# Retimed start and tail: earlier output-weight loads into two raw buffers, a new first fill table, reordered first-head and gate work

A Trainium2 kernel in raw Bass, reviewed for correctness before it was run.

## The reference

~~~python
import jax, jax.numpy as jnp
from jax import lax
import numpy as np
D_MODEL = 1024
BATCH = 1
SEQ = 1024
DEPTH = 2
N_MIXERS = 2
EPS = 1e-6
A_HEADS = 8
A_HEAD_DIM = D_MODEL // A_HEADS
A_KEY_DIM = A_HEADS * A_HEAD_DIM
A_VAL_DIM = A_HEADS * A_HEAD_DIM
A_QKV_DIM = 2 * A_KEY_DIM + A_VAL_DIM
A_IN_DIM = A_QKV_DIM + A_VAL_DIM + 2 * A_HEADS
CONV_WIDTH = 4
CHUNK = 64
B_HEADS = 8
B_HEAD_DIM = D_MODEL // B_HEADS
B_WIDTH = B_HEADS * B_HEAD_DIM
B_IN_DIM = 4 * B_WIDTH
Q_BLOCK = 128
N_A_LAYERS = (DEPTH + 1) // 2
N_B_LAYERS = DEPTH // 2
kernel_name = 'hybrid_gated_deltanet_stick_breaking'
def rmsnorm(x, w):
    xf = x.astype(jnp.float32)
    y = xf * lax.rsqrt(jnp.mean(xf * xf, axis=-1, keepdims=True) + EPS) * w.astype(jnp.float32)
    return y.astype(x.dtype)
def l2norm(x):
    xf = x.astype(jnp.float32)
    return xf * lax.rsqrt(jnp.sum(xf * xf, axis=-1, keepdims=True) + EPS)
def causal_depthwise_conv(x, w):
    K, C = w.shape
    return lax.conv_general_dilated(
        x, w[:, None, :].astype(x.dtype), window_strides=(1,), padding=[(K - 1, 0)],
        dimension_numbers=('NWC', 'WIO', 'NWC'), feature_group_count=C)
def chunk_gated_delta_rule(q, k, v, g, beta):
    Bsz, T, H, Dk = q.shape
    Dv = v.shape[-1]
    N = T // CHUNK
    def to_chunks(a):
        a = a.reshape((Bsz, N, CHUNK, H) + a.shape[3:])
        return jnp.moveaxis(a, 3, 2)
    q, k, v, g, beta = map(to_chunks, (q, k, v, g, beta))
    g = jnp.cumsum(g, axis=-1)
    idx = jnp.arange(CHUNK)
    causal = idx[:, None] >= idx[None, :]
    strict = idx[:, None] > idx[None, :]
    decay = jnp.exp(jnp.where(causal, g[..., :, None] - g[..., None, :], -jnp.inf))
    kb = k * beta[..., None]
    vb = v * beta[..., None]
    lower = jnp.where(strict, jnp.einsum('bnhik,bnhjk->bnhij', kb, k) * decay, 0.0)
    tri = lower + jnp.eye(CHUNK, dtype=jnp.float32)
    rhs = jnp.concatenate([vb, kb * jnp.exp(g)[..., None]], axis=-1)
    sol = lax.linalg.triangular_solve(tri, rhs, left_side=True, lower=True)
    u = sol[..., :Dv]
    w = sol[..., Dv:]
    attn_intra = jnp.einsum('bnhik,bnhjk->bnhij', q, k) * decay
    q_g = q * jnp.exp(g)[..., None]
    k_tail = k * jnp.exp(g[..., -1:] - g)[..., None]
    g_last = jnp.exp(g[..., -1])
    xs = tuple(jnp.moveaxis(a, 1, 0) for a in (u, w, attn_intra, q_g, k_tail, g_last))
    def step(S, inp):
        u_i, w_i, a_i, qg_i, kt_i, gl_i = inp
        v_new = u_i - jnp.einsum('bhck,bhkv->bhcv', w_i, S)
        o_i = jnp.einsum('bhck,bhkv->bhcv', qg_i, S) + jnp.einsum('bhij,bhjv->bhiv', a_i, v_new)
        S = S * gl_i[..., None, None] + jnp.einsum('bhck,bhcv->bhkv', kt_i, v_new)
        return S, o_i
    S0 = jnp.zeros((Bsz, H, Dk, Dv), jnp.float32)
    _, o = lax.scan(step, S0, xs)
    return o.transpose(1, 0, 3, 2, 4).reshape(Bsz, T, H, Dv)
def gated_deltanet_branch(h, w_in, conv_w, a_log, dt_bias, o_norm, w_out):
    Bsz, T, _ = h.shape
    proj = h @ w_in
    qkv, z, b_logit, a_logit = jnp.split(
        proj, [A_QKV_DIM, A_QKV_DIM + A_VAL_DIM, A_QKV_DIM + A_VAL_DIM + A_HEADS], axis=-1)
    qkv = jax.nn.silu(causal_depthwise_conv(qkv, conv_w))
    q, k, v = jnp.split(qkv, [A_KEY_DIM, 2 * A_KEY_DIM], axis=-1)
    q = l2norm(q.reshape(Bsz, T, A_HEADS, A_HEAD_DIM)) * (A_HEAD_DIM ** -0.5)
    k = l2norm(k.reshape(Bsz, T, A_HEADS, A_HEAD_DIM))
    v = v.reshape(Bsz, T, A_HEADS, A_HEAD_DIM).astype(jnp.float32)
    beta = jax.nn.sigmoid(b_logit.astype(jnp.float32))
    g = -jnp.exp(a_log.astype(jnp.float32)) * jax.nn.softplus(
        a_logit.astype(jnp.float32) + dt_bias.astype(jnp.float32))
    o = chunk_gated_delta_rule(q, k, v, g, beta)
    o = rmsnorm(o, o_norm) * jax.nn.silu(z.reshape(Bsz, T, A_HEADS, A_HEAD_DIM).astype(jnp.float32))
    return o.reshape(Bsz, T, A_VAL_DIM).astype(h.dtype) @ w_out
def stick_breaking_branch(h, w_in, w_out):
    Bsz, T, _ = h.shape
    proj = h @ w_in
    q, k, v, gate = jnp.split(proj, 4, axis=-1)
    def heads(t):
        return t.reshape(Bsz, T, B_HEADS, B_HEAD_DIM).transpose(0, 2, 1, 3)
    q, k, v = heads(q), heads(k), heads(v)
    nb = T // Q_BLOCK
    q_blocks = q.reshape(Bsz, B_HEADS, nb, Q_BLOCK, B_HEAD_DIM).transpose(2, 0, 1, 3, 4)
    key_pos = jnp.arange(T)
    scale = B_HEAD_DIM ** -0.5
    def block(args):
        q_blk, start = args
        qpos = start + jnp.arange(Q_BLOCK)
        mask = key_pos[None, :] < qpos[:, None]
        z = jnp.einsum('bhqd,bhsd->bhqs', q_blk, k).astype(jnp.float32) * scale
        log_1m = jnp.where(mask, jax.nn.log_sigmoid(-z), 0.0)
        tail = lax.cumsum(log_1m, axis=3, reverse=True) - log_1m
        A = jnp.where(mask, jnp.exp(jax.nn.log_sigmoid(z) + tail), 0.0)
        return jnp.einsum('bhqs,bhsd->bhqd', A.astype(v.dtype), v)
    o = lax.map(block, (q_blocks, jnp.arange(nb) * Q_BLOCK))
    o = o.transpose(1, 0, 3, 2, 4).reshape(Bsz, T, B_WIDTH)
    return (o * jax.nn.silu(gate)) @ w_out
def setup_inputs(seed: int = 0) -> dict:
    key = jax.random.key(seed)
    ks = jax.random.split(key, 14)
    f32 = jnp.float32
    x = jax.random.normal(ks[0], (BATCH, SEQ, D_MODEL), f32)
    norm_w = 1.0 + 0.02 * jax.random.normal(ks[1], (DEPTH, D_MODEL), f32)
    a_w_in = jax.random.normal(ks[2], (N_A_LAYERS, D_MODEL, A_IN_DIM), f32) * D_MODEL ** -0.5
    a_conv_w = jax.random.normal(ks[3], (N_A_LAYERS, CONV_WIDTH, A_QKV_DIM), f32) * CONV_WIDTH ** -0.5
    a_a_log = jnp.log(jax.random.uniform(ks[4], (N_A_LAYERS, A_HEADS), f32, 1.0, 16.0))
    dt = jnp.exp(jax.random.uniform(ks[5], (N_A_LAYERS, A_HEADS), f32, np.log(1e-3), np.log(1e-1)))
    a_dt_bias = dt + jnp.log(-jnp.expm1(-dt))
    a_o_norm = 1.0 + 0.02 * jax.random.normal(ks[6], (N_A_LAYERS, A_HEAD_DIM), f32)
    a_w_out = jax.random.normal(ks[7], (N_A_LAYERS, A_VAL_DIM, D_MODEL), f32) * A_VAL_DIM ** -0.5
    b_w_in = jax.random.normal(ks[8], (N_B_LAYERS, D_MODEL, B_IN_DIM), f32) * D_MODEL ** -0.5
    b_w_out = jax.random.normal(ks[9], (N_B_LAYERS, B_WIDTH, D_MODEL), f32) * B_WIDTH ** -0.5
    final_norm_w = 1.0 + 0.02 * jax.random.normal(ks[10], (D_MODEL,), f32)
    return {'x': x, 'norm_w': norm_w, 'a_w_in': a_w_in, 'a_conv_w': a_conv_w, 'a_a_log': a_a_log,
            'a_dt_bias': a_dt_bias, 'a_o_norm': a_o_norm, 'a_w_out': a_w_out,
            'b_w_in': b_w_in, 'b_w_out': b_w_out, 'final_norm_w': final_norm_w}
def reference(x, norm_w, a_w_in, a_conv_w, a_a_log, a_dt_bias, a_o_norm, a_w_out, b_w_in, b_w_out, final_norm_w):
    h = x
    for i in range(DEPTH):
        u = rmsnorm(h, norm_w[i])
        j = i // N_MIXERS
        if i % N_MIXERS == 0:
            h = h + gated_deltanet_branch(u, a_w_in[j], a_conv_w[j], a_a_log[j], a_dt_bias[j],
                                          a_o_norm[j], a_w_out[j])
        else:
            h = h + stick_breaking_branch(u, b_w_in[j], b_w_out[j])
    return rmsnorm(h, final_norm_w)
_drawn_inputs = setup_inputs
def setup_inputs(seed=0):
    import zlib
    import numpy as np
    out = dict(_drawn_inputs(seed))
    spreads = {}
    factors = {}
    for name, (base, spread) in spreads.items():
        noise = np.random.default_rng([zlib.crc32(name.encode()), seed]).standard_normal(out[name].shape)
        drawn = base * np.exp(spread * noise) if base else spread * noise
        out[name] = __import__('jax').numpy.asarray(drawn.astype(out[name].dtype))
    for name, factor in factors.items():
        out[name] = (out[name] * factor).astype(out[name].dtype)
    return out
~~~

## The kernel before

This version passed the check below.

Parts that the change does not touch are left out, as marked.

~~~python
from contextlib import ExitStack
from math import log
import concourse.bass as bass
from concourse import mybir
ALU = mybir.AluOpType
ACT = mybir.ActivationFunctionType
F32 = mybir.dt.float32
F32R = mybir.dt.float32r
P = 128
D = 1024
T = 1024
KB = D // P
NC = T // P
H = 8
HALF = 512
MMS = 3 * KB
EPS = 1e-6
SMALL = 16
BLOCKS = P // SMALL
FIRST_LEVEL = 4
LEVELS = 4
SIDE = P // 2
BIG = 1e30
LN_EXP = "natural_log_exp_and_others"
SLOTS = 3 * NC
ROWS_AT = 7
LEVEL_AT = (None, 14, 17, 20)
TAPS_AT = {0: (8, 9), 1: (10, 11), 13: (0,), 14: (1, 2), 16: (3,), 17: (4, 5), 19: (6, 7)}
SLOT_FILL = (6, 9, 10, 8, 2, 8, 10, 11, 11, 11, 11, 11, 10, 8, 6, 6, 8, 6, 6, 8, 6, 6, 6, 8)
FILL_6 = (6, 9, 10, 8, 2, 8, 10, 9, 9, 9, 8, 8) + (6,) * 7 + (8, 6, 6, 6, 3)
FILL_7 = (10,) + (9,) * 23
HI_AT, LO_AT = (16, 4), (17, 13)
LO_AT_LAST = 5
EARLY = 6
HOME = 5
LATE_AT = {(6, 18): (6, 0), (7, 5): (6, 1), (7, 17): (7, 0)}
STEP_FILL = ((12, 23), (10, 15), (9, 13), (8, 11), (0, 15), (0, 12), (0, 2), (15, 23))
FIRST_FILL = 6
ORDER = ("p1", "p6", "p2", "p7", "p5", "p4", "p3")
SECOND_BANK = ("p6", "p7", "p4")
STARTS = ("p1", "p6", "p5")
BY_ACT, BY_DVE = ("p1", "p2"), ("p6", "p7", "p5", "p4", "p3")
PAIRS = 2 * H
RING = 4
class Signal:
    def __init__(self, handle, per, credit=0):
        self.handle, self.per, self.credit = handle, per, credit
    def wait(self, eng, rnd, n):
        eng.wait_ge(self.handle, (rnd + self.credit) * self.per + n)
def build(nc, x, norm_w, a_w_in, a_conv_w, a_a_log, a_dt_bias, a_o_norm, a_w_out,
          b_w_in, b_w_out, final_norm_w, out):
    V, A, G, PE = nc.vector, nc.scalar, nc.gpsimd, nc.tensor
    resid = nc.dram_tensor("resid", (2, KB, P, T), F32).ap()
    o_rows = nc.dram_tensor("o_rows", (EARLY, P, 2, T), F32).ap()
    b_rows = nc.dram_tensor("b_rows", (H - 1, P, 2, T), F32).ap()
# ... lines 56 to 61 left out
    with ExitStack() as ctx:
        def sb(name, shape, dt=F32, stack=ctx):
            return stack.enter_context(nc.sbuf_tensor(name, shape, dt))
        def sem(name):
            return ctx.enter_context(nc.semaphore(name))
        psum = ctx.enter_context(nc.psum_tensor("psum", [P, 8, HALF], F32))
# ... lines 68 to 78 left out
        home = sb("home", [P, HOME, T])
        w_raw = sb("w_raw", [P, 2, KB, P])
        w_hi = sb("w_hi", [P, 2, KB, P], F32R)
        w_lo = sb("w_lo", [P, 2, KB, P], F32R)
# ... lines 83 to 89 left out
        NORM_COL, ONORM_COL = 96, 120
# ... lines 91 to 246 left out
        INV_MM = 3 * LEVELS - 3
        INV_EV = 3 * LEVELS - 4
# ... lines 249 to 285 left out
        engines = 5
        def arrive(eng):
            eng.drain().then_inc(phase, 1)
        def all_arrived(eng, n):
            eng.wait_ge(phase, engines * n)
        B_COLS = (0, D, 3 * D, 2 * D)
        SEQ = ["gate"] + [(part, h) for h in range(2) for part in "qkv"]
        for t in range(H):
            SEQ += [("z", t)] + ([(part, t + 2) for part in "qkv"] if t + 2 < H else [])
        SEQ += [("early", cb) for cb in range(KB)] + [("last", i) for i in range(2)]
        TAIL = [("out", cb) for cb in range(KB)] + [("again", cb) for cb in range(2, KB)]
        SEQ += TAIL
        NUMBER = {key: n for n, key in enumerate(SEQ)}
        FIRST, FREED = {}, {}
        n_groups = 0
        for key in SEQ:
            FIRST[key] = n_groups
            n_groups += 8 if key[0] == "last" else 1 if key in TAIL[2:-1] else 2
            FREED[key] = n_groups
        FREED["last", 0] -= 4
        FREED["out", 0] += 1
        LAST_GROUP = FIRST["last", 0]
        def heads_of(key):
            return EARLY if key[0] == "early" else 2 if key[0] == "last" else KB
        def buffer(key):
            return (NUMBER[key] + (key in TAIL)) % 2
        def tiles(t, key):
            slot = buffer(key)
            if key[0] == "last":
                return t[:, slot].rearrange("p (k c) m -> p k (c m)", k=2)
            return t[:, slot, 0:heads_of(key)]
        def kept(t, cb):
            i = cb - 2
            return t[:, i // 2, i % 2 * 2:i % 2 * 2 + 2, :].rearrange("p b (c m) -> p (b c) m", m=P)
        def is_kept(key):
            return key in TAIL[2:]
        def raw_tiles(key):
            return w_raw_b[:, key[1] % 2] if is_kept(key) else tiles(w_raw, key)
        def hi_tiles(key):
            return kept(t_hi, key[1]) if is_kept(key) else tiles(w_hi, key)
        def lo_tiles(key):
            return kept(t_lo, key[1]) if is_kept(key) else tiles(w_lo, key)
        def load_w(eng, key, src):
            n = NUMBER[key]
            if key in TAIL[2:4]:
                eng.wait_ge(s_lo, FACTORS)
            elif n >= 2:
                eng.wait_ge(lo_done, n - 1)
            eng.dma_start(raw_tiles(key), src).then_inc(w_in[n % 2], 16)
        def split_hi(key):
            n = NUMBER[key]
            A.wait_ge(w_in[n % 2], (n // 2 + 1) * 16)
            if key in (("out", 0), ("out", 1)):
                A.wait_ge(pair_ready, FACTORS - (key == ("out", 0)))
            elif is_kept(key):
                A.wait_ge(pair_ready, FACTORS)
            elif n >= 2:
                A.wait_ge(proj_ready, FREED[SEQ[n - 2]])
            A.activation(hi_tiles(key), raw_tiles(key), ACT.Copy).then_inc(hi_done, 1)
        def split_lo(key):
            G.wait_ge(hi_done, NUMBER[key] + 1)
            G.tensor_tensor(lo_tiles(key), raw_tiles(key), hi_tiles(key).bitcast(F32),
                            ALU.subtract).then_inc(lo_done, 1)
        def after_next(key):
            return SEQ[NUMBER[key] + 2]
        BY_K = ("gate", ("early", 0), ("out", 0))
        def products(key, first, last):
            n, by_k, ks = NUMBER[key], key in BY_K, heads_of(key)
            for m in range(first, last):
                if by_k:
# ... lines 356 to 358 left out
                if m == 0:
                    PE.wait_ge(lo_done, n + 1)
                if k == 0 and part == 0 and n > 0:
                    PE.wait_ge(proj_taken, FIRST[key] + half - 1)
# ... lines 363 to 376 left out
                if k == ks - 1 and part == 2:
                    mm.then_inc(proj_ready, 1)
                elif key == ("z", H - 1) and half == 1 and part == 2:
                    mm.then_inc(u_free, 1)
        def last_group(i):
            half, cb, key = i // KB, i % KB, ("last", i % KB // 4)
            PE.wait_ge(lo_done, NUMBER[key] + 1)
            PE.wait_ge(proj_taken, LAST_GROUP + i - 1)
            PE.wait_ge(ol_lo, 3 + half)
            c = slice(cb % 4 * P, (cb % 4 + 1) * P)
            for k in range(2):
                for part in range(3):
                    mm = PE.matmul(psum[:, i % 2], tiles((w_hi, w_hi, w_lo)[part], key)[:, k, c],
                                   (u_hi, u_lo, u_hi)[part][:, EARLY + k, half * HALF:(half + 1) * HALF],
                                   start=k == 0 and part == 0, stop=k == 1 and part == 2)
            mm.then_inc(proj_ready, 1)
        GROUP = 3 * KB // 2
        PAIR = 7 * GROUP
        FACTORS = 4 + 7 * (PAIRS - 1)
# ... lines 396 to 447 left out
        LO_DVE = [(name, j) for name in ("p1", "p2", "b12", "p3", "p6") for j in range(KB // 2)]
        LO_POOL = [(name, j) for name in ("p5", "p7", "p4") for j in range(KB // 2)]
        HALF_KB = KB // 2
        T_ORDER = [("p5", j) for j in range(HALF_KB)] + [(name, j) for j in range(HALF_KB) for name in ("p7", "p6", "p4")]
        HI_ORDER = [(name, j) for name in ("p1", "p2") for j in range(HALF_KB)] + \
# ... lines 453 to 472 left out
        def pair_products(p, first, last):
            for m in range(first, last):
                g, j, part = m // GROUP, m % GROUP // 3, m % 3
                name, f = ORDER[g], first_of(p) + g
                if j == 0 and part == 0:
                    PE.wait_ge(s_lo, f + 1)
                    if name in ("p2", "p5"):
                        PE.wait_ge(pair_act, 2 * p + (3 if name == "p2" else 4))
                    elif name in ("p7", "p4", "p3"):
                        PE.wait_ge(pair_dve, 5 * p - 5 + {"p7": 1, "p4": 2, "p3": 3}[name])
                    elif p > 1:
                        PE.wait_ge(pair_dve, 5 * p - 5 - (1 if name == "p1" else 0))
                    else:
# ... lines 486 to 491 left out
                mm = PE.matmul(pair_bank(p, name), ring((w_hi, w_hi, w_lo)[part], f)[:, j],
                               right(*((u_hi, t_hi), (u_lo, t_lo), (u_hi, t_hi))[part], name, j),
                               start=name in STARTS and j == 0 and part == 0, stop=j == KB // 2 - 1 and part == 2,
                               skip_group_check=name not in STARTS)
                if j == KB // 2 - 1 and part == 2:
                    mm.then_inc(pair_ready, 1)
# ... lines 498 to 506 left out
        def tail_group(key):
            PE.wait_ge(lo_done, NUMBER["out", key[1]] + 1)
            PE.wait_ge(proj_taken, FIRST["out", 0] + (1, 3)[key[1] - 2] if key in TAIL[2:4] else FIRST[key] - 1)
            tail_products(key, FIRST[key], half_range(int(key[0] == "again")), range(KB)).then_inc(proj_ready, 1)
        SECOND_BANKS = (3, 5)
        OUT_AT = ((0, 1), (1, 3), (3, 5), (5, 6), (6, 7), (7, 7), (7, 7), (7, 7))
        SECOND_AT = {3: ((0, 2), (0, 0)), 4: ((2, 4), (0, 0)), 5: ((4, 6), (0, 1)), 6: ((6, 7), (1, 2)), 7: ((7, 7), (2, 4))}
        FIRST_HALVES = ((("out", 0), 1), (("out", 1), 1), (("out", 0), 0), (("out", 1), 0))
        def second_block(half, first, last):
            if first == 0 and last > 0:
                PE.wait_ge(lo_done, NUMBER["out", 1] + 1)
            for k in range(first, last):
                for part in range(3):
                    mm = PE.matmul(psum[:, SECOND_BANKS[half]], (w_hi, w_hi, w_lo)[part][:, buffer(("out", 1)), k],
                                   (u_hi, u_lo, u_hi)[part][:, k, half_range(half)],
                                   start=k == 0 and part == 0, stop=k == KB - 1 and part == 2)
            if first < last == KB:
                mm.then_inc(proj_ready, 1)
        QUARTERS = [slice(HALF + i * 2 * P, HALF + (i + 1) * 2 * P) for i in range(2)]
        FIN_BEHIND = {TAIL[9 + n]: n for n in range(4)}
        def in_all(fill):
            return [sum(fill[:s + 1]) for s in range(len(fill))]
        FILLS = {-1: ([(part, 1) for part in "qkv"], 0, [n * 3 // 4 for n in in_all(SLOT_FILL)])}
        for t in range(H - 2):
            FILLS[t] = ([("z", t)] + [(part, t + 2) for part in "qkv"], 0, in_all(SLOT_FILL))
        ENDING = [("z", H - 2), ("z", H - 1)] + [("early", cb) for cb in range(KB)]
        FILLS[H - 2] = (ENDING, 0, in_all(FILL_6))
        FILLS[H - 1] = (ENDING, sum(FILL_6), [sum(FILL_6) + n for n in in_all(FILL_7)])
        assert FILLS[H - 1][2][-1] == sum(6 * heads_of(key) for key in ENDING)
        def fill_range(t, s):
            blocks, begin, ends = FILLS[t]
            return blocks, ends[s - 1] if s else begin, ends[s]
        PACKED_AFTER = 4
        def fill(t, s, skip=0, stop=None):
            blocks, first, last = fill_range(t, s)
            if stop is not None:
                last = min(last, first + stop)
            first = min(last, first + skip)
# ... lines 545 to 572 left out
        STEP_AT = [sum(sum(STEP_FILL, ())[:n]) for n in range(2 * NC + 1)]
        class Fill:
            def __init__(self, run, unit):
                self.run, self.unit, self.done = run, unit, 0
            def to(self, products_before):
                while self.run is not None and self.done + self.unit <= products_before:
                    self.run(self.done // self.unit)
                    self.done += self.unit
        Q_BLOCKS = list(range(NC - 1, -1, -1))
        GROUPS = [(s, g) for s in range(NC) for g in range((Q_BLOCKS[s] + 4) // 4)]
# ... lines 583 to 590 left out
        ACT_HOME = (2, 5)
# ... lines 592 to 595 left out
        FIN_BANKS = (2, 4, 6, 2, 4, 6, 0, 2)
        gate_bank = banks(2).rearrange("p (n c) -> p n c", n=NC)
        CONSTS_A = 11 + 3 * LEVELS
        GATE_RAW = 5
        @block.sync
        def _(sp):
# ... lines 602 to 662 left out
            def load_pair(p):
                if p == 0:
                    sp.wait_ge(lo_done, NUMBER["last", 1] + 1)
                elif p == 1:
                    sp.wait_ge(ub_lo_dve, 1)
                else:
# ... lines 669 to 693 left out
                        sp.wait_ge(s_lo, first_of(PAIRS - 1))
                        load_w(sp, ("out", part_no), wbo_v[:, :, part_no * P:(part_no + 1) * P])
                    if (h, part_no) != (H - 2, 1):
                        store_b(h, part_no)
            sp.wait_ge(pair_ready, place(PAIRS - 1, "p5") + 1)
            for k in range(HALF_KB):
                load_b(k)
            sp.wait_ge(pair_ready, FACTORS)
            for k in range(HALF_KB, H - 2):
                load_b(k)
            store_b(H - 2, 1)
            load_b(H - 2)
            for key in TAIL[2:4]:
                load_w(sp, key, wbo_v[:, :, key[1] * P:(key[1] + 1) * P])
            arrive(sp)
            sc_ready.wait(sp, H - 1, NC)
            for k in (0, 1):
                sp.dma_start(xT(k), resid[1, k]).then_inc(x_in[k], 16)
            all_arrived(sp, 2)
            for k in range(2, KB):
                sp.dma_start(xT(k), resid[1, k]).then_inc(x_in[k], 16)
            for key in TAIL[4:KB]:
                load_w(sp, key, wbo_v[:, :, key[1] * P:(key[1] + 1) * P])
                if key == TAIL[5]:
                    sp.dma_start(fin_w[:, :], final_norm_w.rearrange("(a n) -> a n", a=1).broadcast_to((P, D))
                                 ).then_inc(fin_in, 16)
            for n in range(NC):
                sp.wait_ge(fin_done, n + 1)
                sp.dma_start(out_v[n], fin_o[:, n % 4]).then_inc(out_done[n % 4], 16)
            for i in range(4):
                sp.wait_ge(out_done[i], 16 * (NC // 4))
        @block.gpsimd
        def _(pool):
            def select(view, base, channel, pattern, op, fill, n):
                pool.wait_ge(consts, n)
                G.affine_select(out=view, in_=view, compare_op=op, fill=fill, base=base,
                                pattern=pattern, channel_multiplier=channel).then_inc(consts, 1)
            G.memset(ident[:, :], 0.0).then_inc(consts, 1)
# ... lines 732 to 814 left out
            split_lo(("v", 0))
            pool.wait_ge(gate_dve, GATE_RAW + 1)
            for n in range(2):
                decay_sums(0, n)
# ... lines 819 to 860 left out
            def scale_gate(h):
                p = 2 * h + 1
                if h == 0:
                    pool.wait_ge(nrs_done, 2)
                pool.wait_ge(pair_act, 2 * p + 4)
                pool.wait_ge(pair_dve, 5 * p)
# ... lines 867 to 882 left out
        def _(act):
# ... lines 884 to 923 left out
            def inverse_rms(rnd):
                act.wait_ge(nsum_ready, rnd + 1)
                A.activation(rsb[:, :], banks(2), ACT.Ln, bias=eps_d[:, 0:1], scale=1.0 / D).then_inc(nln_done, 1)
                act.wait_ge(nln_done, rnd + 1)
                A.activation(rsb[:, :], rsb[:, :], ACT.Exp, scale=-0.5).then_inc(nrs_done, 1)
            def output_upper(h, part_no):
                t = half_range(1 - part_no)
# ... lines 931 to 953 left out
            act.wait_ge(logit_done, 1)
            A.activation(gtmp[:, 0], logits[:, :, 0:H], ACT.Exp, scale=-1.0).then_inc(gate_act, 1)
            act.wait_ge(row_in, 32)
            A.activation(row_a[:, 2], row_a[:, 0], ACT.Exp).then_inc(gate_act, 1)
            act.wait_ge(gate_dve, 3)
            A.activation(gtmp[:, 2], gtmp[:, 1], ACT.Abs).then_inc(gate_act, 1)
            act.wait_ge(gate_act, 3)
            A.activation(gtmp[:, 2], gtmp[:, 2], ACT.Exp, scale=-1.0).then_inc(gate_act, 1)
            act.wait_ge(gate_act, 4)
            A.activation(gtmp[:, 2], gtmp[:, 2], ACT.Ln, bias=1.0).then_inc(gate_act, 1)
            act.wait_ge(gate_dve, GATE_RAW)
            A.activation(g_parts[:, 0], graw[:, :, :], ACT.Copy).then_inc(graw_hi, 1)
            act.wait_ge(gate_pe, 4)
            gsum = [psum[:, 4, 64 * i:64 * i + 64].rearrange("p (h n) -> p h n", h=H) for i in range(3)]
            A.activation(gtmp[:, 0].rearrange("p n h -> p (n h)").rearrange("p (h n) -> p h n", h=H),
                         gsum[0], ACT.Exp).then_inc(gate_act, 1)
            A.activation(gates[:, :, 2, :], gsum[1], ACT.Exp).then_inc(gate_act, 1)
            A.activation(gates[:, :, 3, :], gsum[2], ACT.Exp).then_inc(gate_act, 1)
            def square_kq(h, n):
                if h > 0:
# ... lines 974 to 1032 left out
            def prepare(h, s):
# ... lines 1034 to 1054 left out
                for l in range(1, LEVELS):
# ... lines 1056 to 1072 left out
                    if s == LEVEL_AT[l]:
                        for g in range(2):
                            inv_mm[g].wait(act, h, 3 * l - 1)
                            A.activation(Xs[0:SIDE, g, :, 0:SIDE], corners(4 + 2 * g), ACT.Copy
                                         ).then_inc(inv_ev[g].handle, 1)
            split_hi(("v", 0))
            split_hi(("q", 1))
            for n in (1, 0):
                silu_conv(0, 1 - n)
                square_kq(0, n)
            split_hi(("k", 1))
            for t in range(-1, H):
                for s in range(SLOTS):
# ... lines 1086 to 1102 left out
                    if (t, s) in LATE_AT:
                        late_hi(*LATE_AT[t, s])
                    for key in blocks_ended(t, s):
                        if after_next(key)[0] != "out":
                            split_hi(after_next(key))
            norm_scale(H - 1, 1)
            late_hi(H - 1, 1)
            for i in range(2 * KB):
                half, cb = i // KB, i % KB
                if i == KB + HALF_KB - 1:
                    factor_hi(0)
                    factor_hi(1)
                if i == 2 * KB - 2:
                    factor_hi(2)
                    factor_hi(3)
                act.wait_ge(proj_taken, LAST_GROUP + i + 1)
                if half == 0:
                    input_hi("p1" if cb < HALF_KB else "p2", cb % HALF_KB)
                    b_square(cb)
                elif cb < HALF_KB:
                    scaled_b12(cb)
                    input_hi("b12", cb)
                    if cb > 0:
                        input_hi("p5", cb - 1)
                elif cb == HALF_KB:
                    input_hi("p5", HALF_KB - 1)
                    input_hi("p3", 0)
# ... lines 1130 to 1134 left out
            def take_pair(p, name):
# ... lines 1136 to 1138 left out
                if p >= 2:
                    if p % 2 == 0:
                        bqk_done.wait(act, p // 2 - 1, 4)
                    elif n == 1:
                        vt_ready.wait(act, p // 2 - 1, 2)
                    else:
# ... lines 1145 to 1194 left out
            def attend(h, follow):
                fill = Fill(None if not follow else lambda e: ended_pair(14 * h + 11 + e), GROUP)
                for s in range(NC):
                    if follow and s < NC - 1 or not follow and s != 1:
                        weights(h, s)
                    if s == 0:
                        ended_pair(14 * h + 10)
                    fill.to(STEP_AT[2 * s])
                    if not follow and s == 0:
                        output_upper(h - 1, 1)
                        split_hi(("out", 0))
                        weights(h, 1)
                    if s + 2 < NC:
                        softplus(h, s + 2)
                    elif follow:
                        softplus(h + 1, s + 2 - NC, s == NC - 2)
                    if not follow and s == 0:
                        split_hi(("out", 1))
                    fill.to(STEP_AT[2 * s + 1])
                    if s == 1:
                        gn_done.wait(act, h, 1)
                        bo_done.wait(act, h - 1, 2)
                        A.activation(b_g[:, :], b_raw[:, 2], ACT.Silu).then_inc(bg_done.handle, 1)
                        A.preload_act_table_set(LN_EXP)
                    if s == 0 and follow and h > 0:
                        output_upper(h - 1, 1)
                    if s == 5 and follow:
                        output_upper(h, 0)
                    if s in (4, 5) and not follow:
                        split_hi(("out", s - 2))
                    if s == 6 and not follow:
                        last_upper(0)
                fill.to(2 * PAIR - GROUP)
            softplus(0, 0)
            for f in range(6, 10):
                ended_pair(f)
            softplus(0, 1)
            for h in range(H - 1):
                attend(h, True)
            attend(H - 1, False)
            last_upper(1)
            arrive(act)
            all_arrived(act, 2)
            def inverse_rms_of_tokens(n):
                act.wait_ge(fin_ready, n + 1)
# ... lines 1240 to 1247 left out
                A.activation(fin_s[:, n, 1:2], fin_s[:, n, 1:2], ACT.Exp, scale=-0.5).then_inc(fin_rs, 1)
            for key in TAIL[4:KB]:
                split_hi(key)
            for n in range(NC):
                inverse_rms_of_tokens(n)
        @block.vector
        def _(dve):
# ... lines 1255 to 1292 left out
            def take_pair(p, name):
# ... lines 1294 to 1299 left out
                if name == "p6":
                    dve.wait_ge(pair_act, 2 * p + 3)
                    if p >= 2 and p % 2 == 1:
                        bg_done.wait(dve, p // 2 - 1, 1)
                        vt_ready.wait(dve, p // 2 - 1, 2)
                    elif p >= 2:
                        bqk_done.wait(dve, p // 2 - 1, 4)
                else:
# ... lines 1308 to 1343 left out
            V.tensor_tensor(logits[:, :, :], gate_bank[:, :, P - 2 * H:P],
                            rs_tok[:, :].unsqueeze(2).broadcast_to((P, NC, 2 * H)), ALU.mult
                            ).then_inc(logit_done, 1)
            dve.wait_ge(gate_act, 1)
            V.tensor_scalar(gtmp[:, 0], gtmp[:, 0], 1.0, None, ALU.add).then_inc(gate_dve, 1)
            dve.wait_ge(gate_dve, 1)
            V.reciprocal(gates[:, :, 0, :], by_head(gtmp[:, 0])).then_inc(gate_dve, 1)
            dve.wait_ge(logit_done, 1)
            dve.wait_ge(row_in, 32)
            V.tensor_tensor(gtmp[:, 1], logits[:, :, H:2 * H],
                            row_a[:, 1:2, :].broadcast_to((P, NC, H)), ALU.add).then_inc(gate_dve, 1)
            dve.wait_ge(gate_act, 5)
            V.scalar_tensor_tensor(out=gtmp[:, 3], in0=gtmp[:, 1], scalar=0.0, in1=gtmp[:, 2],
                                   op0=ALU.max, op1=ALU.add).then_inc(gate_dve, 1)
            dve.wait_ge(gate_dve, 4)
            V.scalar_tensor_tensor(out=graw[:, :, :], in0=by_head(gtmp[:, 3]), scalar=-1.0,
                                   in1=row_a[:, 2, :].unsqueeze(2).broadcast_to((P, H, NC)),
                                   op0=ALU.mult, op1=ALU.mult).then_inc(gate_dve, 1)
            dve.wait_ge(graw_hi, 1)
            dve.wait_ge(gate_dve, GATE_RAW)
            V.tensor_tensor(g_parts[:, 1], graw[:, :, :], g_parts[:, 0].bitcast(F32), ALU.subtract
                            ).then_inc(gate_dve, 1)
            dve.wait_ge(gate_act, 6)
            V.scalar_tensor_tensor(out=gates[:, :, 1, :],
                                   in0=gtmp[:, 0].rearrange("p n h -> p (n h)").rearrange("p (h n) -> p h n", h=H),
                                   scalar=-1.0, in1=gates[:, :, 0, :],
                                   op0=ALU.mult, op1=ALU.mult).then_inc(gate_dve, 1)
            def conv_tap(h, tap_no):
                s, w = tap_no // 4, tap_no % 4
                col = (3 * w + s) * H + h
                tap, by = raw[:, s % 2, w:w + T], cols[:, col:col + 1]
                if w == 0:
                    if h > 0:
                        if s == 2:
                            tok_ready.wait(dve, h - 1, 4)
                        else:
                            norm_done.wait(dve, h - 1, 2)
                            sq_ready.wait(dve, h - 1, 2)
                    dve.wait_ge(proj_taken, FIRST["qkv"[s], h] + 2)
                    V.tensor_scalar(conv[:, s], tap, by, None, ALU.mult).then_inc(convs.handle, 1)
                else:
                    convs.wait(dve, h, tap_no)
                    V.scalar_tensor_tensor(out=conv[:, s], in0=tap, scalar=by, in1=conv[:, s],
                                           op0=ALU.mult, op1=ALU.add).then_inc(convs.handle, 1)
            def take_a(key, half):
                part, h = key
                slot = 0 if part in "qv" or key == ("z", H - 1) else 1
# ... lines 1391 to 1394 left out
                        convs.wait(dve, 0, 8)
                    if part == "k" and h > 1:
                        silu_z.wait(dve, h - 2, 1)
                    if part == "v":
                        convs.wait(dve, h, 4)
                    if part == "z" and h < H - 1:
                        convs.wait(dve, h + 1, 8)
                    if part == "z" and h == H - 1:
                        convs.wait(dve, h, 12)
                dve.wait_ge(proj_ready, FIRST[key] + half + 1)
                V.tensor_tensor(raw[:, slot, 3 + half * HALF:3 + (half + 1) * HALF], psum[:, half],
                                rsb[:, half_range(half)], ALU.mult).then_inc(proj_taken, 1)
            def add_output(cb, group, first_late):
                half = (group - FIRST["early", 0]) % 2 if group < LAST_GROUP else (group - LAST_GROUP) // KB
                if cb >= HOME:
                    dve.wait_ge(late_in, first_late)
                dve.wait_ge(proj_ready, group + 1)
                V.tensor_tensor(xT(cb)[:, half_range(half)], psum[:, group % 2], xT(cb)[:, half_range(half)], ALU.add
                                ).then_inc(proj_taken, 1)
            def take(key, half):
                if key[0] == "early":
                    add_output(key[1], FIRST[key] + half, 16 * (KB - HOME))
                else:
                    take_a(key, half)
            def late_lo(t, half, n):
                dve.wait_ge(ol_hi, n)
# ... lines 1421 to 1445 left out
            def recur(t, s):
                n = s // 3
                if s % 3 == 0 and n > 0:
                    ks_ready.wait(dve, t, n)
                    tok_done.wait(dve, t, 2 if n < 4 else 4)
                    V.scalar_tensor_tensor(out=rhs[:, :], in0=psum[:, 2, 0:P], scalar=gates[:, t, 1, n:n + 1],
                                           in1=v_beta[:, n, :], op0=ALU.mult, op1=ALU.add
                                           ).then_inc(rhs_done.handle, 1)
                if s % 3 == 2 and n < NC - 1:
# ... lines 1455 to 1457 left out
                    else:
                        state_done.wait(dve, t, n)
                        V.scalar_tensor_tensor(out=state[:, (n + 1) % 2], in0=state[:, n % 2],
                                               scalar=gates[:, t, 3, n:n + 1], in1=psum[:, 2, 2 * P:3 * P],
                                               op0=ALU.mult, op1=ALU.add).then_inc(state_done.handle, 1)
                if s == 12:
# ... lines 1464 to 1466 left out
            def gram(h, half):
# ... lines 1468 to 1470 left out
                for i in range(4):
                    n = 4 * half + i
                    L = V.scalar_tensor_tensor(out=dec[:, n, :], in0=psum[:, (6, 4)[half], i * P:(i + 1) * P],
# ... lines 1474 to 1548 left out
            V.tensor_reduce(own_col[:, :], ident[:, :].rearrange("p (b c) -> p c b", b=BLOCKS),
                            axis=mybir.AxisListType.X, op=ALU.add).then_inc(small_const, 1)
            dve.wait_ge(small_const, 1)
            dve.wait_ge(consts, CONSTS_A)
            dve.wait_ge(gate_dve, 7)
            dve.wait_ge(gate_act, 8)
            dve.wait_ge(nrs_done, 1)
            def square_lo(h, n):
                sq_hi_done.wait(dve, h, turn_of(h, n) + 1)
                V.tensor_tensor(sq_lo[n][:, :], sq_kq[n], sq_hi[:, n].bitcast(F32), ALU.subtract
                                ).then_inc(sq_lo_done.handle, 1)
            for part_no, part in enumerate("qkv"):
                for half in range(2):
                    take_a((part, 0), half)
                if part != "v":
                    for tap_no in range(4 * part_no, 4 * part_no + 4):
                        conv_tap(0, tap_no)
                if part == "k":
                    square_lo(0, 1)
            square_lo(0, 0)
            for t in range(-1, H):
                for s in range(SLOTS):
                    if t >= 0:
                        recur(t, s)
                    if s == 0 and t >= 1:
                        copy_o(t - 1, 1)
# ... lines 1575 to 1664 left out
            def last_lower(part_no):
                t = half_range(1 - part_no)
                dve.wait_ge(u_hi_done, KB + part_no + 1)
                V.tensor_tensor(u_lo[:, H - 1, t], o_raw[:, H - 1, t], u_hi[:, H - 1, t].bitcast(F32),
                                ALU.subtract).then_inc(u_lo_done, 1)
            def attend(h, follow):
                fill = Fill(None if not follow else lambda e: ended_pair(14 * h + 11 + e), GROUP)
                if not follow:
# ... lines 1673 to 1734 left out
            dve.wait_ge(res_out, 16 * (KB - HOME + KB))
            dve.wait_ge(nrs_done, 2)
            for part in (slice(0, 2 * P), slice(2 * P, T)):
                scale_qk(0, part)
# ... lines 1739 to 1789 left out
        def _(pe):
# ... lines 1791 to 1799 left out
            def rms_to_tokens(rnd):
                pe.wait_ge(nrs_done, rnd + 1)
                for n in range(NC):
                    mm = PE.matmul(psum[:, 5, n:n + 1], rsb[:, n * P:(n + 1) * P], ident[:, 0:1],
# ... lines 1804 to 1837 left out
            pe.wait_ge(consts, CONSTS_A)
            pe.wait_ge(gate_dve, GATE_RAW)
            pe.wait_ge(rst_done, 1)
            flat_g = flat(graw[:, :, :])
            pe.wait_ge(gate_dve, GATE_RAW + 1)
            pe.wait_ge(masks_done, 2)
            for i, m in enumerate((upto, after, ones)):
# ... lines 1845 to 1972 left out
                                oln_done.wait(pe, h - 1, 1)
                        for g in range(2):
                            inv_ev[g].wait(pe, h, min(3 * l, INV_EV))
                            for i in range(4):
                                rows = changed_rows(l)
                                mm = PE.matmul(psum[0:rows, 5 + 2 * g, i * SIDE:(i + 1) * SIDE], inv[0:SIDE, g, i, 0:rows],
                                               Xs[0:SIDE, g, i, 0:SIDE], start=True, stop=True)
                            mm.then_inc(inv_mm[g].handle, 1)
            for t in range(-1, H):
                for s in range(SLOTS):
                    if s == 0 and t == H - 1:
                        sum_squares_o(t - 1, 1)
                    if t >= 0:
                        recur(t, s)
                    if t + 1 < H:
                        prepare(t + 1, s, t)
                    done = 0
                    if t + 1 < H and s + 1 in LEVEL_AT[1:LEVELS - 1]:
                        done = PACKED_AFTER
                        fill(t, s, 0, done)
                        turn(t + 1, s)
                    if s == 13 and t >= 0:
                        if t + 1 < H:
                            tok_done.wait(pe, t + 1, 1)
                        sum_squares_o(t, 0)
                    fill(t, s, done)
            sum_squares_o(H - 1, 1)
            for i in range(2 * KB):
                last_group(i)
# ... lines 2002 to 2025 left out
            def transpose_a(h, s, g):
                if (s, g) not in GROUPS:
                    return
                i, n = GROUPS.index((s, g)), group_size(s, g)
# ... lines 2030 to 2037 left out
            def weigh(h, s):
# ... lines 2039 to 2041 left out
                if s == 0:
                    vt_done.wait(pe, h, 2)
                elif s == 4:
                    bo_done.wait(pe, h, 1)
                for blk in range(qb + 1):
# ... lines 2047 to 2049 left out
            def transpose_v(h, half):
# ... lines 2051 to 2060 left out
                mm.then_inc(vt_ready.handle, 1)
            def attend(h, follow):
                fill = Fill(None if not follow else lambda m: project(h + 1, m, m + 1), 1)
                for s in range(NC):
# ... lines 2065 to 2132 left out
_INS = ["x", "norm_w", "a_w_in", "a_conv_w", "a_a_log", "a_dt_bias", "a_o_norm", "a_w_out",
        "b_w_in", "b_w_out", "final_norm_w"]
def kernel(**inputs):
# ... lines 2136 to 2140 left out
    for name in _INS:
        a = np.ascontiguousarray(inputs[name])
        arrays[f"in_{name}"] = a
        args.append(nc.dram_tensor(f"in_{name}", a.shape, mybir.dt.from_np(a.dtype), kind="ExternalInput").ap())
    out = nc.dram_tensor("out", inputs["x"].shape, F32, kind="ExternalOutput").ap()
# ... lines 2146 to 2149 left out
~~~

## The change

The change shortens idle stretches at both ends of the kernel. Output-weight blocks 4 and 5 are prefetched into `w_raw` during the last head's attention, before the second barrier, and blocks 6 and 7 reuse `w_raw_b`. At the start, the vector engine takes the first q block before finishing the gate coefficients, and PE starts its first filler products before the first prepare step under a dedicated table `FILL_FIRST`. A few scalar-engine splits move to later points where they should stall less.

~~~diff
--- before.py
+++ after.py
@@ -26,8 +26,9 @@
 ROWS_AT = 7
 LEVEL_AT = (None, 14, 17, 20)
 TAPS_AT = {0: (8, 9), 1: (10, 11), 13: (0,), 14: (1, 2), 16: (3,), 17: (4, 5), 19: (6, 7)}
 SLOT_FILL = (6, 9, 10, 8, 2, 8, 10, 11, 11, 11, 11, 11, 10, 8, 6, 6, 8, 6, 6, 8, 6, 6, 6, 8)
+FILL_FIRST = (8, 8, 8, 7, 3, 7, 8, 9, 9, 9, 9, 8, 6, 5) + (4,) * 10
 FILL_6 = (6, 9, 10, 8, 2, 8, 10, 9, 9, 9, 8, 8) + (6,) * 7 + (8, 6, 6, 6, 3)
 FILL_7 = (10,) + (9,) * 23
 HI_AT, LO_AT = (16, 4), (17, 13)
 LO_AT_LAST = 5
@@ -319,17 +320,21 @@
             return t[:, i // 2, i % 2 * 2:i % 2 * 2 + 2, :].rearrange("p b (c m) -> p (b c) m", m=P)
         def is_kept(key):
             return key in TAIL[2:]
         def raw_tiles(key):
-            return w_raw_b[:, key[1] % 2] if is_kept(key) else tiles(w_raw, key)
+            return (w_raw, w_raw_b)[key[1] // 2 % 2][:, key[1] % 2] if is_kept(key) else tiles(w_raw, key)
         def hi_tiles(key):
             return kept(t_hi, key[1]) if is_kept(key) else tiles(w_hi, key)
         def lo_tiles(key):
             return kept(t_lo, key[1]) if is_kept(key) else tiles(w_lo, key)
         def load_w(eng, key, src):
             n = NUMBER[key]
             if key in TAIL[2:4]:
                 eng.wait_ge(s_lo, FACTORS)
+            elif key in TAIL[4:6]:
+                eng.wait_ge(lo_done, NUMBER["out", 1] + 1)
+            elif key in TAIL[6:KB]:
+                eng.wait_ge(lo_done, NUMBER["out", 3] + 1)
             elif n >= 2:
                 eng.wait_ge(lo_done, n - 1)
             eng.dma_start(raw_tiles(key), src).then_inc(w_in[n % 2], 16)
         def split_hi(key):
@@ -525,9 +530,9 @@
         QUARTERS = [slice(HALF + i * 2 * P, HALF + (i + 1) * 2 * P) for i in range(2)]
         FIN_BEHIND = {TAIL[9 + n]: n for n in range(4)}
         def in_all(fill):
             return [sum(fill[:s + 1]) for s in range(len(fill))]
-        FILLS = {-1: ([(part, 1) for part in "qkv"], 0, [n * 3 // 4 for n in in_all(SLOT_FILL)])}
+        FILLS = {-1: ([(part, 1) for part in "qkv"], 0, in_all(FILL_FIRST))}
         for t in range(H - 2):
             FILLS[t] = ([("z", t)] + [(part, t + 2) for part in "qkv"], 0, in_all(SLOT_FILL))
         ENDING = [("z", H - 2), ("z", H - 1)] + [("early", cb) for cb in range(KB)]
         FILLS[H - 2] = (ENDING, 0, in_all(FILL_6))
@@ -702,20 +707,20 @@
             for k in range(HALF_KB, H - 2):
                 load_b(k)
             store_b(H - 2, 1)
             load_b(H - 2)
-            for key in TAIL[2:4]:
+            for key in TAIL[2:6]:
                 load_w(sp, key, wbo_v[:, :, key[1] * P:(key[1] + 1) * P])
             arrive(sp)
             sc_ready.wait(sp, H - 1, NC)
             for k in (0, 1):
                 sp.dma_start(xT(k), resid[1, k]).then_inc(x_in[k], 16)
             all_arrived(sp, 2)
             for k in range(2, KB):
                 sp.dma_start(xT(k), resid[1, k]).then_inc(x_in[k], 16)
-            for key in TAIL[4:KB]:
+            for key in TAIL[6:KB]:
                 load_w(sp, key, wbo_v[:, :, key[1] * P:(key[1] + 1) * P])
-                if key == TAIL[5]:
+                if key == TAIL[6]:
                     sp.dma_start(fin_w[:, :], final_norm_w.rearrange("(a n) -> a n", a=1).broadcast_to((P, D))
                                  ).then_inc(fin_in, 16)
             for n in range(NC):
                 sp.wait_ge(fin_done, n + 1)
@@ -1111,9 +1116,9 @@
                 half, cb = i // KB, i % KB
                 if i == KB + HALF_KB - 1:
                     factor_hi(0)
                     factor_hi(1)
-                if i == 2 * KB - 2:
+                if i == 2 * KB - 1:
                     factor_hi(2)
                     factor_hi(3)
                 act.wait_ge(proj_taken, LAST_GROUP + i + 1)
                 if half == 0:
@@ -1219,12 +1224,13 @@
                     if s == 0 and follow and h > 0:
                         output_upper(h - 1, 1)
                     if s == 5 and follow:
                         output_upper(h, 0)
-                    if s in (4, 5) and not follow:
-                        split_hi(("out", s - 2))
                     if s == 6 and not follow:
                         last_upper(0)
+                        split_hi(("out", 2))
+                    if s == NC - 1 and not follow:
+                        split_hi(("out", 3))
                 fill.to(2 * PAIR - GROUP)
             softplus(0, 0)
             for f in range(6, 10):
                 ended_pair(f)
@@ -1362,13 +1368,8 @@
             dve.wait_ge(graw_hi, 1)
             dve.wait_ge(gate_dve, GATE_RAW)
             V.tensor_tensor(g_parts[:, 1], graw[:, :, :], g_parts[:, 0].bitcast(F32), ALU.subtract
                             ).then_inc(gate_dve, 1)
-            dve.wait_ge(gate_act, 6)
-            V.scalar_tensor_tensor(out=gates[:, :, 1, :],
-                                   in0=gtmp[:, 0].rearrange("p n h -> p (n h)").rearrange("p (h n) -> p h n", h=H),
-                                   scalar=-1.0, in1=gates[:, :, 0, :],
-                                   op0=ALU.mult, op1=ALU.mult).then_inc(gate_dve, 1)
             def conv_tap(h, tap_no):
                 s, w = tap_no // 4, tap_no % 4
                 col = (3 * w + s) * H + h
                 tap, by = raw[:, s % 2, w:w + T], cols[:, col:col + 1]
@@ -1403,8 +1404,16 @@
                         convs.wait(dve, h, 12)
                 dve.wait_ge(proj_ready, FIRST[key] + half + 1)
                 V.tensor_tensor(raw[:, slot, 3 + half * HALF:3 + (half + 1) * HALF], psum[:, half],
                                 rsb[:, half_range(half)], ALU.mult).then_inc(proj_taken, 1)
+            dve.wait_ge(nrs_done, 1)
+            for half in range(2):
+                take_a(("q", 0), half)
+            dve.wait_ge(gate_act, 6)
+            V.scalar_tensor_tensor(out=gates[:, :, 1, :],
+                                   in0=gtmp[:, 0].rearrange("p n h -> p (n h)").rearrange("p (h n) -> p h n", h=H),
+                                   scalar=-1.0, in1=gates[:, :, 0, :],
+                                   op0=ALU.mult, op1=ALU.mult).then_inc(gate_dve, 1)
             def add_output(cb, group, first_late):
                 half = (group - FIRST["early", 0]) % 2 if group < LAST_GROUP else (group - LAST_GROUP) // KB
                 if cb >= HOME:
                     dve.wait_ge(late_in, first_late)
@@ -1557,10 +1566,11 @@
                 sq_hi_done.wait(dve, h, turn_of(h, n) + 1)
                 V.tensor_tensor(sq_lo[n][:, :], sq_kq[n], sq_hi[:, n].bitcast(F32), ALU.subtract
                                 ).then_inc(sq_lo_done.handle, 1)
             for part_no, part in enumerate("qkv"):
-                for half in range(2):
-                    take_a((part, 0), half)
+                if part != "q":
+                    for half in range(2):
+                        take_a((part, 0), half)
                 if part != "v":
                     for tap_no in range(4 * part_no, 4 * part_no + 4):
                         conv_tap(0, tap_no)
                 if part == "k":
@@ -1981,13 +1991,16 @@
             for t in range(-1, H):
                 for s in range(SLOTS):
                     if s == 0 and t == H - 1:
                         sum_squares_o(t - 1, 1)
+                    done = 0
+                    if (t, s) == (-1, 0):
+                        done = FILL_FIRST[0]
+                        fill(t, s)
                     if t >= 0:
                         recur(t, s)
                     if t + 1 < H:
                         prepare(t + 1, s, t)
-                    done = 0
                     if t + 1 < H and s + 1 in LEVEL_AT[1:LEVELS - 1]:
                         done = PACKED_AFTER
                         fill(t, s, 0, done)
                         turn(t + 1, s)
~~~

## The check

The check is the build for the chip, then a run in the instruction-level simulator with its race detector on. The run must end, and the outputs must be finite and agree with the reference within bounds. The ways it can end:

A. it passes
B. a data race: two accesses to the same memory (SBUF, PSUM or DRAM) that nothing orders, a PSUM bank conflict among them
C. a semaphore race: a wait that different increments can meet, or an increment or clear that is not ordered with a wait and can change what the wait sees
D. deadlock or hang: instructions wait on each other for ever, whether the build finds the cycle, the simulator stops, or the run times out
E. NaN or inf turns up in an output or on the way
F. wrong values: finite, but they differ from the reference by more than the check allows
G. a read of memory that was never written or still holds another tile's data, or an access out of bounds
H. the build refuses the kernel: no space, an operand or instruction that the hardware rules do not allow, or a check of the builder such as low-precision accumulation
I. the chip stops the program with an error

## The review, before the run

**Output-weight raw buffers.** `raw_tiles` now gives out2/out3 `w_raw_b`, out4/out5 `w_raw[:, 0]`/`w_raw[:, 1]`, and out6/out7 `w_raw_b`.
- The earlier users of `w_raw` are out0 and out1, whose `buffer` values are 0 and 1.
- The load of out4 waits `lo_done >= NUMBER["out", 1] + 1` = 45. Pool's `split_lo` waits for `hi_done`, so both the ACT and Pool reads of out0 and out1 are complete.
- Out6 and out7 wait for 47, which covers out2 and out3. The byte reuse is ordered.

**Load semaphores: the least trusted place.** `load_w` increments `w_in[n % 2]`. Out2, out4 and out6 have n = 45, 47 and 49, all on `w_in[1]`. Out3, out5 and out7 share `w_in[0]`.
- The old rule made out4 wait for `lo_done >= 46`, which proved that out2 had landed. The new wait of 45 does not.
- Out4's DMA can therefore be in flight with out2's. `split_hi(("out", 2))` waits for 23*16, which increments from both could meet. Out6 against out4 has the same shape.
- The Trainium skill's "DMA: Bandwidth & Descriptors" warns against exactly this sharing and advises one semaphore per in-flight slot.
- The passing version already had this shape. Out2 waited only for `s_lo >= FACTORS`, while out0 (n = 43) used the same `w_in[1]`, and no visible line ordered out2's issue after out0's landing.
- All these loads leave the SP queue in order. Out2 is issued well before ACT asks for it at step 6.
- Final totals agree: out4 needs 24*16, out5 25*16, out6 25*16 and out7 26*16.

**SP progress.** SP now blocks before `arrive(sp)` until out1 is split. That split needs ACT step 0 of the last head, the out1 load and `pair_ready >= FACTORS`, none of which lies behind this SP wait. `fin_w` still follows a load gated by `lo_done >= 47`, as before.

**Later ACT splits.** Out2 and out3 now follow `last_upper(0)` at step 6 and step 7. They keep the order that `hi_done` counting needs. Their products over tokens 0–511 include head 7, so they need `last_upper(1)` anyway. A hang would need Pool to wait for out2 before serving an attention step. Pool's order there is not shown.

**`factor_hi(2)` and `factor_hi(3)` at i = 15.** The index is still inside `range(2 * KB)`, so both still run, after factors 0 and 1. A hang would need a Pool or DVE wait on them before work that ACT needs at i = 14. That is unseen but unlikely.

**`FILL_FIRST`.** It has 24 entries: the first 14 sum to 104 and ten fours bring it to 144, which is three blocks of 48.
- Half ends 24, 48, 72, 96, 120 and 144 fall in slots 2, 6, 9, 12, 17 and 23.
- q1 overwrites raw slot 0 at slot 2, after v0's taps at slots 0 and 1.
- v1 overwrites it at slot 17, after q1's tap 3 at slot 16.

**First fill before `prepare`.** `done = FILL_FIRST[0]` makes the later `fill(t, s, done)` empty, so nothing repeats. Product 0 of q1 needs `proj_taken >= 7`, which is v0's first half. DVE provides it without waiting for `prepare(0, 0)` in the lines shown.

**Early q0 take.**
- It gains `dve.wait_ge(nrs_done, 1)` for `rsb`, and `take_a` itself waits for `proj_ready`.
- The conv taps still follow the `consts` wait, so the raw padding is safe.
- `gate_dve` keeps its sequence: the moved coefficient is still increment 7, after 6. PE's gate sums need only 6.
- q0 is skipped in the later loop, so `proj_taken` is not counted twice.

**Numerics and shapes.** The arithmetic, operands and dtypes are unchanged.

Chances: A 61%, B 6%, C 19%, D 7%, E 1%, F 3%, G 1%, H 1%, I 1%.

Forecast: A.

## The result

The version failed with a semaphore race.

~~~text
SemaphoreRace: Activation (I-3343) waits for semaphore $113 w_in1 >= 368, which can be met by SP (I-336) (incremented it to 368) and also by SP (I-340) (incremented it to 384): on hardware the wait may pass after either.
~~~

## The repair

A later version passed the same check. Against the failing version:

~~~diff
--- before.py
+++ after.py
@@ -320,32 +320,38 @@
             return t[:, i // 2, i % 2 * 2:i % 2 * 2 + 2, :].rearrange("p b (c m) -> p (b c) m", m=P)
         def is_kept(key):
             return key in TAIL[2:]
         def raw_tiles(key):
             return (w_raw, w_raw_b)[key[1] // 2 % 2][:, key[1] % 2] if is_kept(key) else tiles(w_raw, key)
         def hi_tiles(key):
             return kept(t_hi, key[1]) if is_kept(key) else tiles(w_hi, key)
         def lo_tiles(key):
             return kept(t_lo, key[1]) if is_kept(key) else tiles(w_lo, key)
+        def arrival(key):
+            n = NUMBER[key]
+            if key in TAIL[4:6]:
+                return pair_in[key[1] % 2], 32 * (PAIRS // 2) + 16
+            return w_in[n % 2], (n // 2 + (0 if key in TAIL[6:KB] else 1)) * 16
         def load_w(eng, key, src):
             n = NUMBER[key]
             if key in TAIL[2:4]:
                 eng.wait_ge(s_lo, FACTORS)
             elif key in TAIL[4:6]:
                 eng.wait_ge(lo_done, NUMBER["out", 1] + 1)
             elif key in TAIL[6:KB]:
                 eng.wait_ge(lo_done, NUMBER["out", 3] + 1)
             elif n >= 2:
                 eng.wait_ge(lo_done, n - 1)
-            eng.dma_start(raw_tiles(key), src).then_inc(w_in[n % 2], 16)
+            arrived, _ = arrival(key)
+            eng.dma_start(raw_tiles(key), src).then_inc(arrived, 16)
         def split_hi(key):
             n = NUMBER[key]
-            A.wait_ge(w_in[n % 2], (n // 2 + 1) * 16)
+            A.wait_ge(*arrival(key))
             if key in (("out", 0), ("out", 1)):
                 A.wait_ge(pair_ready, FACTORS - (key == ("out", 0)))
             elif is_kept(key):
                 A.wait_ge(pair_ready, FACTORS)
             elif n >= 2:
                 A.wait_ge(proj_ready, FREED[SEQ[n - 2]])
             A.activation(hi_tiles(key), raw_tiles(key), ACT.Copy).then_inc(hi_done, 1)
         def split_lo(key):
             G.wait_ge(hi_done, NUMBER[key] + 1)
~~~

## Which parts matter

Each of these was run through the same check:

- only the part of the repair at lines 329 to 329 (from `def load_w(eng, key, src):`) of the failing version: failed with a semaphore race, as before

## Why

**The fault.** The change lets the loads of output-weight blocks 2 and 4 be in flight together while both count on one semaphore. Blocks 3 and 5 are in the same position.

**Numbers.** In `SEQ`, `("out", 0)` is number 43, so out2, out4 and out6 are 45, 47 and 49. `load_w` increments `w_in[n % 2]`, which is `w_in[1]` for all three. `split_hi` waits for `(n // 2 + 1) * 16`. That gives 23 * 16 = 368 for out2 and 24 * 16 = 384 for out4. These are the two values in the tool's message: the Activation wait is `split_hi(("out", 2))`, and the SP increments to 368 and 384 are the loads of out2 and out4.

**What ordered them before.** Two things did.
- The old `load_w` made out4 wait for `lo_done >= n - 1` = 46. That is Pool's low split of out2, which follows ACT's high split and so ACT's wait for 368.
- The out4 load also stood after `all_arrived(sp, 2)`. ACT reaches the `arrive(act)` that stands before `all_arrived(act, 2)` only after it has split out2 and out3.

**What the change removed.** The loop became `for key in TAIL[2:6]`, placed before `arrive(sp)`. Out4 now waits for `lo_done` of `NUMBER["out", 1] + 1` = 45, which proves that the blocks up to out1 have been split and says nothing of out2.

In ACT's code, `split_hi(("out", 1))` is in step 0 of `attend(H - 1, False)`, and `split_hi(("out", 2))` is in step 6. Between the two, SP may issue out4 while out2 has not landed and ACT has not passed its wait. The wait for 368 can then be met by either increment.

The byte reuse is sound. Out1's readers of `w_raw` are finished at 45, so only the counting is at fault.

**Pairs of the same shape that the message does not name.** Out3 (wait 384 on `w_in[0]`) stands against out5. Out4's wait for 384 stands against out6, whose load waits for `all_arrived(sp, 2)` and `lo_done >= 47`, both of which can be met before ACT has split out4. Out5 stands against out7 in the same way.

**The repair.** `arrival` gives each block its semaphore and its target.
- Out4 and out5 move to `pair_in[0]` and `pair_in[1]`, with target 32 * 8 + 16 = 272. The 256 in it reads as the total left by the pair loads, whose lines are not shown. SP has already waited for `pair_ready >= FACTORS`, so the pair weights have been used by then.
- Out6 and out7 stay on `w_in` with targets one load lower, 24 * 16 = 384 and 25 * 16 = 400, because out4 and out5 no longer add to it. Their `lo_done >= 47` gate now proves that out2 and out3, the previous users, have been waited for.

This cures the race: none of the pairs named above shares a counter any more. It does not merely silence the check.

**Which lines matter.** The part run alone, at line 329, is the place where the definition of `arrival` is inserted. Nothing calls it there, and the version failed as before. The working lines are the two uses, `then_inc(arrived, 16)` and `A.wait_ge(*arrival(key))`, and they belong together. With the `load_w` use alone, out6's wait for 400 would never be met (not run). The repair leaves `FILL_FIRST`, the early q0 take, the moved gate coefficient, the `factor_hi` move and the later splits as they were, and the version passed with them.

**Not settled.** Out0 and out2 also share `w_in[1]`, and they passed in both good versions. The printed lines do not show what orders them.

## On a chip

Yes, it could do harm: ACT could pass its wait while part of out2 had not landed, and would then split stale bytes of `w_raw_b` into out2's tile in `t_hi`, giving wrong values without an error. This rests on the Trainium skill's "DMA: Bandwidth & Descriptors", which says that up to 16 engines add to a DMA's semaphore independently and that stale partitions were seen on trn2 when two DMAs in flight shared one; no run of this kernel on a chip is shown.

## The review in hindsight

The review found the exact fault and then forecast A. It wrote that "Out4's DMA can therefore be in flight with out2's" and that the wait for 23*16 is one "which increments from both could meet". That is the tool's message, yet C received 19%.

The step that went wrong was "The passing version already had this shape." It compared out4 against out2 with out0 against out2, and offered only that "no visible line ordered" the latter pair. With many lines left out, a missing sight of an order is not a missing order, and the earlier pass is better evidence that one existed. For out4 the old orders were visible: `lo_done >= 46`, which the review itself quoted, and the place of the load after `all_arrived(sp, 2)`. The change removed both.

The other support, "All these loads leave the SP queue in order. Out2 is issued well before ACT asks for it", speaks of issue and timing, not completion. "Final totals agree" counts increments correctly but says nothing about which increment meets which wait.

The buffer-reuse check, the `gate_dve` sequence and the `FILL_FIRST` sums are consistent with the repaired version, which passes with those parts unchanged.

## What to carry to other kernels

When a load is moved earlier, check two things separately: that its buffer is free, and that it cannot be issued while the previous load on its semaphore has not landed and a wait for that load is still outstanding. A gate that proves the first may have been the only proof of the second before it was loosened. For each wait value, ask whether the next load on that semaphore can be issued before the wait has passed, while the load that it counts has not landed; if so, gate the next load behind one of the two, or give it its own semaphore and recompute every later target on both. In-order issue on one queue does not order completions, as the Trainium skill's DMA page says.
